# LayerNorm-2 tail: pre-norm values kept in PSUM, a 640-column split over Scalar, GpSimd and Vector, and diagonal matrices built during the last expert

A Trainium2 kernel in raw Bass, reviewed for correctness before it was run.

## The reference

~~~python
import jax, jax.numpy as jnp
from jax import lax
import numpy as np
D_MODEL = 1024
BATCH = 1
SEQ = 512
DEPTH = 1
D_MIX = D_MODEL
D_RG = D_MIX // 2
D_SC = D_MIX - D_RG
RG_HEADS = 8
RG_HEAD_DIM = D_RG // RG_HEADS
RG_CONV = 4
RG_C = 8.0
SC_GROUPS = 8
SC_CONV = 3
D_IN_PROJ = 2 * D_RG + 3 * D_SC
N_GROUPS = 4
EXPERTS_PER_GROUP = 8
N_EXPERTS = N_GROUPS * EXPERTS_PER_GROUP
TOP_K = 2
D_EXPERT = D_MODEL // 4
LN_EPS = 1e-5
DEEPNORM_ALPHA = (2 * DEPTH) ** 0.25
DEEPNORM_BETA = (8 * DEPTH) ** -0.25
kernel_name = "hymba_rglru_shortconv_hmoe_deepnorm"
def layer_norm(x, g, b):
    xf = x.astype(jnp.float32)
    mu = jnp.mean(xf, axis=-1, keepdims=True)
    var = jnp.mean(jnp.square(xf - mu), axis=-1, keepdims=True)
    y = (xf - mu) * lax.rsqrt(var + LN_EPS) * g.astype(jnp.float32) + b.astype(jnp.float32)
    return y.astype(x.dtype)
def causal_depthwise_conv(x, w):
    k, c = w.shape
    rhs = w.astype(x.dtype)[:, None, :]
    return lax.conv_general_dilated(
        x, rhs, window_strides=(1,), padding=[(k - 1, 0)],
        dimension_numbers=("NWC", "WIO", "NWC"), feature_group_count=c)
def _linear_recurrence_combine(e1, e2):
    a1, b1 = e1
    a2, b2 = e2
    return (a1 * a2, a2 * b1 + b2)
def rg_lru(xc, gate_a_w, gate_a_b, gate_x_w, gate_x_b, lam):
    bsz, s, _ = xc.shape
    xh = xc.reshape(bsz, s, RG_HEADS, RG_HEAD_DIM)
    r = jax.nn.sigmoid(jnp.einsum("bshi,hij->bshj", xh, gate_a_w).reshape(bsz, s, D_RG) + gate_a_b)
    i = jax.nn.sigmoid(jnp.einsum("bshi,hij->bshj", xh, gate_x_w).reshape(bsz, s, D_RG) + gate_x_b)
    r = r.astype(jnp.float32)
    i = i.astype(jnp.float32)
    log_a = -RG_C * r * jax.nn.softplus(-lam.astype(jnp.float32))
    a = jnp.exp(log_a)
    mult = jnp.sqrt(-jnp.expm1(2.0 * log_a))
    u = mult * (i * xc.astype(jnp.float32))
    _, h = lax.associative_scan(_linear_recurrence_combine, (a, u), axis=1)
    return h.astype(xc.dtype)
def hybrid_token_mixer(x, w_in, rg_conv_w, rg_conv_b, rg_gate_a_w, rg_gate_a_b,
                       rg_gate_x_w, rg_gate_x_b, rg_lambda, sc_conv_w, w_out):
    proj = jnp.einsum("bsd,de->bse", x, w_in)
    splits = [D_RG, 2 * D_RG, 2 * D_RG + D_SC, 2 * D_RG + 2 * D_SC]
    rg_x, rg_gate, sc_b, sc_c, sc_v = jnp.split(proj, splits, axis=-1)
    xc = causal_depthwise_conv(rg_x, rg_conv_w) + rg_conv_b
    h = rg_lru(xc, rg_gate_a_w, rg_gate_a_b, rg_gate_x_w, rg_gate_x_b, rg_lambda)
    y_rg = h * jax.nn.gelu(rg_gate)
    y_sc = sc_b * causal_depthwise_conv(sc_c * sc_v, sc_conv_w)
    y = jnp.concatenate([y_rg, y_sc], axis=-1)
    return jnp.einsum("bse,ed->bsd", y, w_out)
def hierarchical_moe(x, router_group_w, router_group_b, router_expert_w, router_expert_b,
                     exp_w_gate, exp_w_up, exp_w_down):
    bsz, s, d = x.shape
    t = x.reshape(bsz * s, d)
    g_logits = (t @ router_group_w + router_group_b).astype(jnp.float32)
    g_prob = jax.nn.softmax(g_logits, axis=-1)
    g_top_p, g_idx = lax.top_k(g_prob, 1)
    e_logits = (t @ router_expert_w + router_expert_b).astype(jnp.float32)
    e_logits = e_logits.reshape(-1, N_GROUPS, EXPERTS_PER_GROUP)
    e_sel = jnp.take_along_axis(e_logits, g_idx[:, :, None], axis=1)[:, 0]
    e_top_v, e_top_i = lax.top_k(e_sel, TOP_K)
    weights = jax.nn.softmax(e_top_v, axis=-1) * g_top_p
    global_idx = g_idx * EXPERTS_PER_GROUP + e_top_i
    combine = jnp.sum(jax.nn.one_hot(global_idx, N_EXPERTS, dtype=jnp.float32) * weights[..., None], axis=1)
    combine = combine.astype(x.dtype)
    hg = jnp.einsum("td,edf->tef", t, exp_w_gate)
    hu = jnp.einsum("td,edf->tef", t, exp_w_up)
    hid = jax.nn.silu(hg) * hu * combine[:, :, None]
    out = jnp.einsum("tef,efd->td", hid, exp_w_down)
    return out.reshape(bsz, s, d)
def setup_inputs(seed: int = 0) -> dict:
    key = jax.random.key(seed)
    ks = jax.random.split(key, 24)
    f32 = jnp.float32
    nrm = lambda k, shape, scale: jax.random.normal(k, shape, f32) * scale
    x = jax.random.normal(ks[0], (BATCH, SEQ, D_MODEL), f32)
    w_in = nrm(ks[1], (D_MODEL, D_IN_PROJ), D_MODEL ** -0.5)
    rg_conv_w = nrm(ks[2], (RG_CONV, D_RG), RG_CONV ** -0.5)
    rg_conv_b = nrm(ks[3], (D_RG,), 0.02)
    rg_gate_a_w = nrm(ks[4], (RG_HEADS, RG_HEAD_DIM, RG_HEAD_DIM), RG_HEAD_DIM ** -0.5)
    rg_gate_a_b = nrm(ks[5], (D_RG,), 0.02)
    rg_gate_x_w = nrm(ks[6], (RG_HEADS, RG_HEAD_DIM, RG_HEAD_DIM), RG_HEAD_DIM ** -0.5)
    rg_gate_x_b = nrm(ks[7], (D_RG,), 0.02)
    u = jax.random.uniform(ks[8], (D_RG,), f32, 0.9, 0.999)
    sq = u ** (1.0 / RG_C)
    rg_lambda = jnp.log(sq) - jnp.log1p(-sq)
    sc_conv_w = nrm(ks[9], (SC_CONV, D_SC), SC_CONV ** -0.5)
    w_out = nrm(ks[10], (D_MIX, D_MODEL), D_MIX ** -0.5) * DEEPNORM_BETA
    ln1_g = 1.0 + nrm(ks[11], (D_MODEL,), 0.02)
    ln1_b = nrm(ks[12], (D_MODEL,), 0.02)
    router_group_w = nrm(ks[13], (D_MODEL, N_GROUPS), D_MODEL ** -0.5)
    router_group_b = nrm(ks[14], (N_GROUPS,), 0.01)
    router_expert_w = nrm(ks[15], (D_MODEL, N_EXPERTS), D_MODEL ** -0.5)
    router_expert_b = nrm(ks[16], (N_EXPERTS,), 0.01)
    exp_w_gate = nrm(ks[17], (N_EXPERTS, D_MODEL, D_EXPERT), D_MODEL ** -0.5)
    exp_w_up = nrm(ks[18], (N_EXPERTS, D_MODEL, D_EXPERT), D_MODEL ** -0.5)
    exp_w_down = nrm(ks[19], (N_EXPERTS, D_EXPERT, D_MODEL), D_EXPERT ** -0.5) * DEEPNORM_BETA
    ln2_g = 1.0 + nrm(ks[20], (D_MODEL,), 0.02)
    ln2_b = nrm(ks[21], (D_MODEL,), 0.02)
    return {"x": x, "w_in": w_in, "rg_conv_w": rg_conv_w, "rg_conv_b": rg_conv_b,
            "rg_gate_a_w": rg_gate_a_w, "rg_gate_a_b": rg_gate_a_b,
            "rg_gate_x_w": rg_gate_x_w, "rg_gate_x_b": rg_gate_x_b,
            "rg_lambda": rg_lambda, "sc_conv_w": sc_conv_w, "w_out": w_out,
            "ln1_g": ln1_g, "ln1_b": ln1_b,
            "router_group_w": router_group_w, "router_group_b": router_group_b,
            "router_expert_w": router_expert_w, "router_expert_b": router_expert_b,
            "exp_w_gate": exp_w_gate, "exp_w_up": exp_w_up, "exp_w_down": exp_w_down,
            "ln2_g": ln2_g, "ln2_b": ln2_b}
def reference(x, w_in, rg_conv_w, rg_conv_b, rg_gate_a_w, rg_gate_a_b, rg_gate_x_w,
              rg_gate_x_b, rg_lambda, sc_conv_w, w_out, ln1_g, ln1_b,
              router_group_w, router_group_b, router_expert_w, router_expert_b,
              exp_w_gate, exp_w_up, exp_w_down, ln2_g, ln2_b):
    h = x
    for _ in range(DEPTH):
        mix = hybrid_token_mixer(h, w_in, rg_conv_w, rg_conv_b, rg_gate_a_w, rg_gate_a_b,
                                 rg_gate_x_w, rg_gate_x_b, rg_lambda, sc_conv_w, w_out)
        h = layer_norm(DEEPNORM_ALPHA * h + mix, ln1_g, ln1_b)
        ffn = hierarchical_moe(h, router_group_w, router_group_b, router_expert_w,
                               router_expert_b, exp_w_gate, exp_w_up, exp_w_down)
        h = layer_norm(DEEPNORM_ALPHA * h + ffn, ln2_g, ln2_b)
    return h
_drawn_inputs = setup_inputs
def setup_inputs(seed=0):
    import zlib
    import numpy as np
    out = dict(_drawn_inputs(seed))
    spreads = {}
    factors = {'rg_gate_a_b': 36.758,
     'rg_gate_x_b': 35.302,
     'router_group_b': 18.269,
     'router_expert_b': 8.0,
     'ln2_g': 8.72,
     'ln2_b': 8.116}
    for name, (base, spread) in spreads.items():
        noise = np.random.default_rng([zlib.crc32(name.encode()), seed]).standard_normal(out[name].shape)
        drawn = base * np.exp(spread * noise) if base else spread * noise
        out[name] = __import__('jax').numpy.asarray(drawn.astype(out[name].dtype))
    for name, factor in factors.items():
        out[name] = (out[name] * factor).astype(out[name].dtype)
    return out
~~~

## The kernel before

This version passed the check below.

Parts that the change does not touch are left out, as marked.

~~~python
from contextlib import ExitStack
import concourse.bass as bass
from concourse import mybir
F32 = mybir.dt.float32
F32R = mybir.dt.float32r
BF16 = mybir.dt.bfloat16
F16 = mybir.dt.float16
U32 = mybir.dt.uint32
I32 = mybir.dt.int32
ALU = mybir.AluOpType
ACT = mybir.ActivationFunctionType
AX = mybir.AxisListType.X
P = 128
BLOCK = 64
LAID = 6
RING = LAID + 2
ROWS = 2
TOP_K = 2
RG_C = 8.0
LN_EPS = 1e-5
ALPHA = 2.0 ** 0.25
FAR = 1e30
RNE = 12582912.0
NO_ROW = 4096.0
WARM_UP_START = 14
WARM_UP_COUNTS = 30
WARM_UP_FIRST = 8
LOG_TERMS = 9
PIECES = 4
# ... lines 30 to 33 left out
):
    _, T, D = x.shape
    RG_TAPS, D_RG = rg_conv_w.shape
    SC_TAPS, D_SC = sc_conv_w.shape
    N_GROUPS = router_group_w.shape[1]
    N_EXP, _, F = exp_w_gate.shape
    PER_GROUP = N_EXP // N_GROUPS
    NR = N_GROUPS + N_EXP
    TT = T // P
    KT = D // P
    CT = D_RG // P
    H = D // 2
    CHUNK = 2048
    WCOLS = CHUNK // KT
    N_IN = 5 * D_RG // WCOLS
    N_OUT = D * D // P // CHUNK
    N_CHUNKS = N_IN + N_OUT
    HL = 3
    PER_BLOCK = D_RG // WCOLS
    MAX_OVER = TOP_K * T // BLOCK
    ITEMS = N_EXP + MAX_OVER
    assert T == 512 and D == 1024 and D_RG == D_SC == 512 and F == 256 and N_OUT == 4
    PARAMS = RG_TAPS + 4 + SC_TAPS
    P_RGW, P_RGB, P_AB, P_XB, P_LAM, P_SCW = 0, RG_TAPS, RG_TAPS + 1, RG_TAPS + 2, RG_TAPS + 3, RG_TAPS + 4
    with ExitStack() as ctx:
# ... lines 59 to 142 left out
        SLOT = 24576
# ... lines 144 to 155 left out
        PAD = RG_TAPS - 1
# ... lines 157 to 179 left out
        y_base = ring + 5 * SLOT + 16384
        def y_cols(lo, k, skip):
            c = skip + (lo * KT + k) * P
            return slice(c, c + P)
        def y_tiles(lo, k):
            return y_first[:, :, y_cols(lo, k, 4096)], y_rest[:, y_cols(lo, k, 0)]
        def y_tile(lo, k, t):
            return y_first[:, t, y_cols(lo, k, 4096)] if t < Y3 else y_rest[:, y_cols(lo, k, 0)]
        def by_tiles(src):
            return src[:, 0:Y3 * P].rearrange("p (t n) -> p t n", t=Y3), src[:, Y3 * P:]
        par_rows = at("par_rows", [PARAMS, D_RG], F32, shared)
        iota_i = at("iota_i", [P, 140], I32, y_base + 4096)
        tanh3 = at("tanh3", [P, T], F32, y_base + 2048)
        wg = at("wg", [P, CT, 2, 64], F32, shared_y + 4096)
        bias_across = at("bias_across", [P, CT, PARAMS], F32, shared_y + 6144)
        th = [tanhs[:, j, :] for j in range(3)] + [tanh3[:, :]]
        h1 = at("h1", [P, TT, D], F32, ring + SLOT)
        ln2g = at("ln2g", [P, D], F32, ring + SLOT + 16384)
        ln2b = at("ln2b", [P, D], F32, ring + SLOT + 20480)
        pair_y = [[at(f"pair_y{k}_{t}", [P, D], F32, ring + 2 * SLOT + 4096 * (TOP_K * t + k)) for k in range(TOP_K)] for t in range(TT)]
        diag = at("diag", [P, 1 + TOP_K * TT, P], F32, ring + 3 * SLOT + 8192)
        NP = TOP_K * TT
        route = shared + 9216
        chosen = at("chosen", [P, TOP_K, TT, N_EXP], F32, route)
        prod = at("prod", [P, TOP_K, TT, N_EXP], F32, route + 1024)
        masked = at("masked", [P, TT, N_EXP], F32, route + 2048)
        hot_slot = at("hot_slot", [P, NP, BLOCK], F16, shared + 4096)
        hot_x = at("hot_x", [P, NP, N_EXP], F16, shared + 5120)
        hot_y = at("hot_y", [P, NP, N_EXP], F16, shared + 5632)
        over_match = at("over_match", [P, NP, MAX_OVER], F32, route + 2048)
        over_x_hot = at("over_x_hot", [P, NP, MAX_OVER], F16, route + 2560)
        over_y_hot = at("over_y_hot", [P, NP, MAX_OVER], F16, route + 2816)
        hot_first = at("hot_first", [P, TT, BLOCK], F32, route + 2048)
        over_slot = at("over_slot", [P, NP, BLOCK], F16, wr_place)
        over_cmp = at("over_cmp", [1, MAX_OVER, N_EXP], F16, route + 3072)
        assert wr_place + NP * BLOCK * 2 <= wr_place + KT * NR * 4
        DVE_ADDED = 1
        def z_of(t, h):
            return pair_y[t][1][:, h * H:(h + 1) * H] if t < DVE_ADDED else psum[2 * t + h][:, :]
        h1_rows = nc.dram_tensor("h1_rows", (2 * T, H), F32, kind="Internal").ap()
        y_pairs = nc.dram_tensor("y_pairs", (2 * TOP_K * T, H), F32, kind="Internal").ap()
        psum = [ctx.enter_context(nc.psum_tensor(f"bank{b}", [P, 512], F32)) for b in range(8)]
        def sem(name):
            return ctx.enter_context(nc.semaphore(name))
        params_in = sem("params_in")
        gates_in = sem("gates_in")
        x_in = [sem(f"x_in{q}") for q in range(PIECES)]
        raw_in = [sem(f"raw_in{b}") for b in range(2)]
        raw_first = [sem(f"raw_first{q}") for q in range(PIECES)]
        ln1_in = sem("ln1_in")
        ln2_in = sem("ln2_in")
        router_in = sem("router_in")
        gu_in = [sem(f"gu_in{s}") for s in range(RING)]
        dn_in = [sem(f"dn_in{s}") for s in range(RING)]
        over_gu_in = sem("over_gu_in")
        over_dn_in = sem("over_dn_in")
        ident_done = sem("ident_done")
        const_pool = sem("const_pool")
        const_done = sem("const_done")
        pads_zero = sem("pads_zero")
        par_turned = sem("par_turned")
        par_ready = sem("par_ready")
        x_turned = sem("x_turned")
        xT_hi_ready = sem("xT_hi_ready")
        xT_lo_ready = sem("xT_lo_ready")
        w_hi_first = sem("w_hi_first")
        w_lo_first = sem("w_lo_first")
        w_hi_ready = sem("w_hi_ready")
        w_lo_ready = sem("w_lo_ready")
# ... lines 249 to 287 left out
        gexp_ready = sem("gexp_ready")
        weights_ready = sem("weights_ready")
        dve = sem("dve_chain")
        act_chain = sem("act_chain")
# ... lines 292 to 298 left out
        xTg_ready = sem("xTg_ready")
        gu_summed = sem("gu_summed")
        gated_ready = sem("gated_ready")
        hid_ready = sem("hid_ready")
# ... lines 303 to 308 left out
        h1_in = sem("h1_in")
        diag_ready = sem("diag_ready")
        z_summed = sem("z_summed")
        var2_ready = sem("var2_ready")
# ... lines 313 to 322 left out
        BLOCK_ORDER = (0, 1, 3, 4, 2)
# ... lines 324 to 329 left out
        def chunks_used(eng, n):
# ... lines 331 to 334 left out
            else:
                eng.wait_ge(mixed, TT)
        def static(i):
            return isinstance(i, int)
        def halves_of(rows, n):
# ... lines 340 to 378 left out
        def _(sp_):
            def load_x(q):
                cols = slice(q * D // PIECES, (q + 1) * D // PIECES)
                sp_.dma_start(xres[:, :, cols], x_rows_dram[:, cols].rearrange("(t p) d -> p t d", p=P)).then_inc(x_in[q], 16)
            def load_first(q):
                ks = slice(q * KT // PIECES, (q + 1) * KT // PIECES)
# ... lines 385 to 388 left out
            for c in range(1, N_CHUNKS):
# ... lines 390 to 393 left out
                sp_.dma_start(raw[c % 2][:, :].rearrange("p (k n) -> p k n", k=k),
                              w_in_chunk(c) if c < N_IN else w_out_chunk(c)).then_inc(raw_in[c % 2], 16)
            def load_gu(e, s, done):
                sp_.dma_start(gu_place(s, 0), gu_of(exp_w_gate, e)).then_inc(done, 16)
# ... lines 398 to 427 left out
            def refill_gu(q, r):
                sp_.wait_ge(gu_summed, used_by(q, r) + 1)
                load_gu(q + r * RING, slot_of(q), gu_in[slot_of(q)])
            def refill_dn(q, r):
# ... lines 432 to 443 left out
            last_of_1 = max(q for q in range(N_EXP) if slot_of(q) == 1)
            sp_.wait_ge(gu_summed, last_of_1 + 1)
            sp_.dma_start(h1[:, :, :].rearrange("p t (a h) -> p t a h", a=2),
                          h1_rows.rearrange("(t p a) h -> p t a h", p=P, a=2)).then_inc(h1_in, 16)
# ... lines 448 to 453 left out
            sp_.wait_ge(y_scattered[(N_EXP - 4) % ROWS], 16 * ((N_EXP - 4) // ROWS + 1))
            sp_.dma_start(ln2g[:, :], row(ln2_g).to_broadcast([P, D])).then_inc(ln2_in, 16)
            sp_.dma_start(ln2b[:, :], row(ln2_b).to_broadcast([P, D])).then_inc(ln2_in, 16)
            n = sp_.value_load(n_over[0:1, 0:1], min_val=0, max_val=MAX_OVER)
            sp_.wait_ge(y_scattered[0], 16 * n + mains(0))
            for b in range(1, ROWS):
                sp_.wait_ge(y_scattered[b], mains(b))
            for t in range(TT):
                for k in range(TOP_K):
                    src = y_pairs[2 * (k * T + t * P):2 * (k * T + (t + 1) * P), :]
                    sp_.dma_start(pair_y[t][k][:, :], src.rearrange("(p a) h -> p (a h)", a=2)).then_inc(pairs_in[t][k], 16)
            for t in range(TT - 1):
                sp_.wait_ge(out_ready_pool, t + 1)
                sp_.wait_ge(out_ready, t + 1)
                sp_.dma_start(out_rows[t * P:(t + 1) * P, :], pair_y[t][1][:, :]).then_inc(out_stored, 16)
            for h in range(2):
                sp_.wait_ge(out_ready, TT + h)
                cols = slice(h * H, (h + 1) * H)
                sp_.dma_start(out_rows[(TT - 1) * P:, cols], pair_y[TT - 1][1][:, cols]).then_inc(out_stored, 16)
            sp_.wait_ge(out_stored, 16 * (TT + 1))
        @block.gpsimd
        def _(pool):
            pool.memset(ident[:, :], 0.0).then_inc(ident_done, 1)
            pool.wait_ge(ident_done, 1)
            pool.affine_select(out=ident[:, :], in_=ident[:, :], compare_op=ALU.not_equal, fill=1.0,
# ... lines 479 to 539 left out
            SCATTER_LAG = 2
            for i in range(N_EXP + SCATTER_LAG):
                if i + ROWS < N_EXP:
                    pool.wait_ge(xg_turned, i + 1)
                    gather(i % ROWS, x_rows[:, i + ROWS:i + ROWS + 1])
                done = i - SCATTER_LAG
                if done == 0:
                    pool.wait_ge(rows_ready, 2)
                if done >= 0:
                    pool.wait_ge(y_copied, done + 1)
                    scatter(done % ROWS, y_rows[:, done:done + 1])
            def over_rows(j):
                i, n = j + N_EXP, j * 5
                pool.wait_ge(rows_ready, 4)
                pool.wait_ge(pool_chain, n + 1)
                pool.tensor_tensor(held[:, :], held[:, :], held[:, :], ALU.mult).then_inc(pool_chain, 1)
                pool.tensor_copy(x_row_now[:, :], x_rows[:, bass.ds(i, 1)]).then_inc(pool_chain, 1)
                pool.tensor_copy(y_row_now[:, :], y_rows[:, bass.ds(i, 1)]).then_inc(pool_chain, 1)
                pool.wait_ge(pool_chain, n + 4)
                pool.wait_ge(xg_turned, i)
                pool.tensor_tensor(held[:, :], held[:, :], held[:, :], ALU.mult).then_inc(pool_chain, 1)
                gather(0, x_row_now[:, :])
                pool.wait_ge(pool_chain, n + 5)
                pool.wait_ge(y_copied, i + 1)
                pool.tensor_tensor(held[:, :], held[:, :], held[:, :], ALU.mult).then_inc(pool_chain, 1)
                scatter(0, y_row_now[:, :])
                pool.wait_ge(y_scattered[0], 16 * j + 16 + mains(0))
                pool.wait_ge(pool_chain, n + 6)
            overflow(pool, over_rows)
            pool.wait_ge(ln2_in, 32)
            for t in range(TT - 1):
                z = pair_y[t][1][:, 0:H]
                pool.wait_ge(normed2, t + 1)
                pool.tensor_tensor(z, z, ln2g[:, 0:H], ALU.mult).then_inc(out_scaled, 1)
                pool.wait_ge(out_scaled, t + 1)
                pool.tensor_tensor(z, z, ln2b[:, 0:H], ALU.add).then_inc(out_ready_pool, 1)
        @block.scalar
        def _(act):
            for n, v in enumerate((rg_conv_w, row(rg_conv_b), row(rg_gate_a_b), row(rg_gate_x_b), row(rg_lambda), sc_conv_w)):
                at_row = (P_RGW, P_RGB, P_AB, P_XB, P_LAM, P_SCW)[n]
                act.dma_start(par_rows[at_row:at_row + v.shape[0], :], v).then_inc(params_in, 16)
            def first_cols(t, q):
                return t[:, q * CHUNK // PIECES:(q + 1) * CHUNK // PIECES]
            def split_hi_first(q):
                act.wait_ge(raw_first[q], 16)
                act.activation(first_cols(w_hi[0], q), first_cols(raw[0], q), ACT.Copy).then_inc(w_hi_first if q < PIECES - 1 else w_hi_ready, 1)
            def split_hi(c):
                act.wait_ge(raw_in[c % 2], 16 * (c // 2 + c % 2))
                if c == N_CHUNKS - 1:
                    act.wait_ge(w_lo_ready, c)
                elif c >= HL:
                    chunks_used(act, c - HL + 1)
                act.activation(w_hi[c][:, :], raw[c % 2][:, :], ACT.Copy).then_inc(w_hi_ready, 1)
            for k in range(KT):
                if k % (KT // PIECES) == 0:
                    split_hi_first(k * PIECES // KT)
                act.wait_ge(x_turned, k + 1)
                act.activation(xT_hi[:, k, :], psum[k][:, :], ACT.Copy).then_inc(xT_hi_ready, 1)
            def evacuate(c, func, dst):
                for n in range(2):
                    act.wait_ge(projected, 2 * c + n + 1)
                    act.activation(dst[2 * (c % 2) + n], psum[(2 * c + n) % 4][:, :], func).then_inc(act_evacuated, 1)
            def y_split_hi(k, src):
                act.wait_ge(y_ready, k + 1)
                dst, parts = y_tiles(0, k), by_tiles(src)
                act.activation(dst[0], parts[0], ACT.Copy)
                act.activation(dst[1], parts[1], ACT.Copy).then_inc(y_hi_ready, 1)
            split_hi(1)
            act.wait_ge(par_ready, 2)
            act.activation(sp[:, 0, :], par[:, :, P_LAM], ACT.Abs).then_inc(lam_abs, 1)
            act.wait_ge(lam_abs, 1)
            act.activation(sp[:, 1, :], sp[:, 0, :], ACT.Exp, scale=-1.0).then_inc(lam_exp, 1)
            pad_dst = [t[:, PAD:PAD + T] for t in rg_pad]
            for s in range(N_CHUNKS - 2):
                split_hi(s + 2)
                if s in (1, 2):
                    evacuate(s - 1, ACT.Copy, pad_dst)
                if s in (3, 4):
                    evacuate(s - 1, ACT.Gelu_apprx_tanh, [gelu_g[:, j, :] for j in range(CT)])
                if s in (4, 5):
                    if s == 5:
                        act.wait_ge(xc_ready, CT)
                        evacuate(s - 1, ACT.Copy, [t[:, :] for t in sc_c])
                    for j in range(2 * s - 8, 2 * s - 6):
                        act.wait_ge(gates_summed, j + 1)
                        for which, dst, at_bias in ((0, gr[j], P_AB), (1, gi[j], P_XB)):
                            src = slice(64 * which, 64 * which + 64)
                            for q in range(2):
                                bias = (par if q == which else bias_across)[src, j, at_bias:at_bias + 1]
                                act.activation(dst[64 * q:64 * q + 64, :], psum[4 + 2 * (j % 2) + q][src, :], ACT.Sigmoid, bias=bias).then_inc(gates_ready, 1)
                if s == 6:
                    for j in range(CT):
                        act.wait_ge(drive_sq, j + 1)
                        act.activation(conv[j][:, 0:T], conv[j][:, 0:T], ACT.Sqrt).then_inc(drive_root, 1)
                if s == 6:
                    evacuate(s - 1, ACT.Copy, [t[:, :] for t in sc_c])
                if s == 5:
                    act.wait_ge(c8_ready, 1)
                    for j in range(CT):
                        act.wait_ge(gates_ready, 4 * j + 2)
                        act.activation(th[j], gr[j][:, :], ACT.Tanh, scale=nc8[:, j:j + 1]).then_inc(act_chain, 1)
                        act.wait_ge(act_chain, j + 1)
                        act.activation(gr[j][:, :], gr[j][:, :], ACT.Exp, scale=c8[:, j:j + 1]).then_inc(decay_in, 1)
                if s == 7:
                    for j in range(CT):
                        y_split_hi(j, th[j])
                if s == 10:
                    for j in range(CT):
                        y_split_hi(CT + j, y_sc[j][:, :])
            def copy_h1T(t):
                for n in range(2):
                    act.wait_ge(h1_turned, 2 * t + n + 1)
                    if t >= 2:
                        act.wait_ge(logits_summed, t - 1)
                    act.activation(h1T[t % 2][:, 4 * n:4 * n + 4, :], psum[4 + 2 * (t % 2) + n][:, :], ACT.Copy).then_inc(h1T_ready, 1)
            for t in range(TT):
                act.wait_ge(var_ready, t + 1)
                act.activation(rstd[:, t:t + 1], rstd[:, t:t + 1], ACT.Sqrt).then_inc(dev_ready, 1)
                if t >= 1:
                    copy_h1T(t - 1)
            copy_h1T(TT - 1)
            act.wait_ge(gdiff_ready, 2)
            act.activation(gexp[:, :, :], gexp[:, :, :], ACT.Exp).then_inc(gexp_ready, 1)
            act.activation(vexp[:, :], vdiff[:, :], ACT.Exp).then_inc(gexp_ready, 1)
            def gate(i, b, lag):
                act.wait_ge(gu_summed, i + 1)
                wait_free(act, hid_ready, i, lag)
                act.activation(gated[b][:, :], psum[2 + b][0:BLOCK, 0:F], ACT.Silu).then_inc(gated_ready, 1)
            def copy_y(i, b, yb, scattered):
                act.wait_ge(dn_summed, i + 1)
                if not static(scattered) or scattered > 0:
                    act.wait_ge(y_scattered[yb], scattered)
                act.activation(ys[yb][:, :], psum[6 + b][:, :], ACT.Copy).then_inc(y_copied, 1)
            def copy_main_y(q, r):
                copy_y(q + r * RING, q % 2, q % ROWS, before(q, r))
            def act_item(q, r):
                if static(r) and q == 0:
                    act.wait_ge(table_summed, 2)
                gate(q + r * RING, q % 2, 2)
                if q >= 1:
                    copy_main_y(q - 1, r)
            rounds(act, act_item)
            copy_main_y(N_EXP - 1, 0)
            def act_over(j):
                gate(j + N_EXP, 0, 1)
                copy_y(j + N_EXP, 0, 0, 16 * j + mains(0))
            overflow(act, act_over)
            act.activation(diag[:, 0, :], ident[:, :], ACT.Copy, scale=ALPHA).then_inc(diag_ready, 1)
            act.wait_ge(weights_ready, 1)
            for t in range(TT):
                for k in range(TOP_K):
                    act.activation(diag[:, 1 + TOP_K * t + k, :], ident[:, :], ACT.Copy, scale=weight[:, k, t:t + 1]).then_inc(diag_ready, 1)
            for t in range(TT):
                act.wait_ge(var2_ready, t + 1)
                act.activation(rstd[:, t:t + 1], rstd[:, t:t + 1], ACT.Sqrt).then_inc(dev2_ready, 1)
                if t < TT - 1:
                    act.wait_ge(moments2_ready, t + 1)
                    act.activation(pair_y[t][1][:, 0:H], z_of(t, 0), ACT.Identity,
                                   bias=shift[:, t:t + 1], scale=rstd[:, t:t + 1]).then_inc(normed2, 1)
        @block.tensor
        def _(pe):
            def keep_busy(bank, n):
                for _ in range(n):
                    pe.transpose(bank[:, 0:P], ident[:, :], ident[:, :])
            pe.wait_ge(ident_done, 2)
            keep_busy(psum[7], WARM_UP_START)
            def turn_x_columns(q):
                pe.wait_ge(x_in[q], 16)
                for k in range(q * KT // PIECES, (q + 1) * KT // PIECES):
                    for t in range(TT):
                        mm = pe.transpose(psum[k][:, t * P:(t + 1) * P], xres[:, t, k * P:(k + 1) * P], ident[:, :])
                    mm.then_inc(x_turned, 1)
            turn_x_columns(0)
            def products(dst, a_hi, a_lo, b_hi, b_lo, start, stop):
                pe.matmul(dst, a_hi, b_hi, start=start, stop=False)
                pe.matmul(dst, a_hi, b_lo, start=False, stop=False)
                return pe.matmul(dst, a_lo, b_hi, start=False, stop=stop)
            for c in range(N_IN):
                hi, lo = (w[c][:, :].rearrange("p (k n) -> p k n", k=KT) for w in (w_hi, w_lo))
                if c == 0:
                    for q in range(PIECES):
                        if q < PIECES - 1:
                            pe.wait_ge(w_hi_first, q + 1)
                            pe.wait_ge(w_lo_first, q + 1)
                        else:
                            pe.wait_ge(w_hi_ready, 1)
                            pe.wait_ge(w_lo_ready, 1)
                        for n in range(2):
                            if q < PIECES - 1 and n == 1:
                                turn_x_columns(q + 1)
                            for k in range(q * KT // PIECES, (q + 1) * KT // PIECES):
# ... lines 731 to 735 left out
                            if q == PIECES - 1:
                                mm.then_inc(projected, 1)
                else:
                    pe.wait_ge(w_hi_ready, c + 1)
                    pe.wait_ge(w_lo_ready, c + 1)
                for n in range(2 if c else 0):
                    if c < 2:
                        pe.wait_ge(xT_lo_ready, 2 * c + n + 1)
                    elif c < 8:
                        pe.wait_ge(act_evacuated, 2 * (c - 2) + n + 1)
                    else:
                        pe.wait_ge(dve_evacuated, 2 * (c - 8) + n + 1)
                    bank = psum[(2 * c + n) % 4]
# ... lines 749 to 752 left out
                if c == 0:
                    pe.wait_ge(params_in, 16 * 6)
                    for j in range(CT):
                        pe.transpose(psum[7][:, j * PARAMS:(j + 1) * PARAMS], par_rows[:, j * P:(j + 1) * P], ident[0:PARAMS, 0:PARAMS])
                    for j in range(CT):
                        for q in range(2):
                            other = j * P + 64 * (1 - q)
                            mm = pe.matmul(psum[7][64 * q:64 * q + 64, (CT + j) * PARAMS:(CT + j + 1) * PARAMS],
                                           par_rows[:, other:other + 64], ident[0:PARAMS, 0:PARAMS], start=True, stop=True)
                    mm.then_inc(par_turned, 1)
                if c in (3, 4):
                    pe.wait_ge(gates_in, 32)
                    for j in range(2 * c - 6, 2 * c - 4):
# ... lines 766 to 768 left out
                        for q in range(2):
                            h = slice(64 * q, 64 * q + 64)
                            mm = pe.matmul(psum[4 + 2 * (j % 2) + q][:, :], wg[h, j, :, :].rearrange("p a n -> p (a n)"), conv[j][h, :], start=True, stop=True)
                        mm.then_inc(gates_summed, 1)
            def out_products(c, t, first, last):
                hi, lo = (w[c][:, :].rearrange("p (k n) -> p k n", k=4) for w in (w_hi, w_lo))
                kh = (c - N_IN) % 2
                bank = psum[(4 if c - N_IN < 2 else 0) + t]
                for k in range(4):
                    mm = products(bank[:, :], y_tile(0, 4 * kh + k, t), y_tile(1, 4 * kh + k, t), hi[:, k, :], lo[:, k, :],
                                  first and k == 0, last and k == 3)
                return mm
            for c in (N_IN, N_IN + 1):
# ... lines 782 to 792 left out
            for c in (N_IN + 2, N_IN + 3):
                pe.wait_ge(w_hi_ready, c + 1)
                pe.wait_ge(w_lo_ready, c + 1)
            def turn_h1(t, halves=(0, 1)):
                if t >= 2:
                    pe.wait_ge(h1T_ready, 2 * (t - 1))
# ... lines 799 to 869 left out
            def gate_up(i, s, b, lag, loads):
# ... lines 871 to 873 left out
                for k in range(KT):
                    h, j = divmod(k, 4)
                    for which in range(2):
                        mm = pe.matmul(psum[2 + b][BLOCK * which:BLOCK * which + BLOCK, 0:F],
                                       xTg[b][:, j, h * BLOCK:(h + 1) * BLOCK], wgu[s][:, which, k, :],
                                       start=k == 0, stop=k == KT - 1)
                mm.then_inc(gu_summed, 1)
            def gate_up_first(js):
                for j in js:
# ... lines 883 to 908 left out
            def pe_item(q, r):
                if q > 1 and (not static(r) or q + 1 < N_EXP):
                    turn_main_x(q + 1, r)
                if q == 0:
# ... lines 913 to 917 left out
                    pe.wait_ge(xTg_ready, 1)
                    gate_up_first((2, 3)).then_inc(gu_summed, 1)
                    pe.wait_ge(hot_ready, 3)
                    sum_rows(6, 0, hot_slot, hot_y).then_inc(table_summed, 1)
# ... lines 922 to 946 left out
            pe.wait_ge(h1_in, 16)
            pe.wait_ge(diag_ready, 1)
            for t in range(TT):
                for h in range(2):
                    pe.matmul(psum[2 * t + h][:, :], diag[:, 0, :], h1[:, t, h * H:(h + 1) * H], start=True, stop=False)
            pe.wait_ge(diag_ready, 1 + TOP_K * TT)
            for t in range(TT):
                last = 0 if t < DVE_ADDED else TOP_K - 1
# ... lines 955 to 962 left out
        def _(dve_):
# ... lines 964 to 969 left out
            def split_lo(c):
                v.wait_ge(w_hi_ready, c + 1)
                v.tensor_tensor(w_lo[c][:, :], raw[c % 2][:, :], w_hi[c][:, :], ALU.subtract).then_inc(w_lo_ready, 1)
            def step(ins):
                chain[0] += 1
                ins.then_inc(dve, 1)
            def before_last():
                v.wait_ge(dve, chain[0] - 1)
            def split_lo_first(q):
# ... lines 979 to 981 left out
                else:
                    v.wait_ge(w_hi_ready, 1)
                v.tensor_tensor(w_lo[0][:, cols], raw[0][:, cols], w_hi[0][:, cols], ALU.subtract).then_inc(w_lo_first if q < PIECES - 1 else w_lo_ready, 1)
            for k in range(KT):
                if k % (KT // PIECES) == 0:
# ... lines 987 to 1008 left out
            v.tensor_scalar(c8[:, :], tmp, -RG_C, None, ALU.mult).then_inc(c8_ready, 1)
            def taps(dst, src, j, first, n, bias, done=None):
                w = lambda i: par[:, j, first + i:first + i + 1]
                if bias is None:
# ... lines 1013 to 1048 left out
            def y_split_lo(k, src):
                v.wait_ge(y_hi_ready, k + 1)
                hi, dst, parts = y_tiles(0, k), y_tiles(1, k), by_tiles(src)
                v.tensor_tensor(dst[0], parts[0], hi[0], ALU.subtract)
                v.tensor_tensor(dst[1], parts[1], hi[1], ALU.subtract).then_inc(y_lo_ready, 1)
            for s in range(N_CHUNKS - 2):
                if s == 7:
# ... lines 1056 to 1090 left out
            def take_moments(t, var_done):
                link(v.bn_aggr(moments[:, t, :], stats[:, t, :, :]))
                v.tensor_scalar(rstd[:, t:t + 1], moments[:, t, 1:2], LN_EPS, None, ALU.add).then_inc(var_done, 1)
            def take_logits(t):
                v.wait_ge(logits_summed, t + 1)
# ... lines 1096 to 1113 left out
            EARLY, LATE = slice(0, TT - 1), TT - 1
# ... lines 1115 to 1179 left out
            def copy_xT(i, b, lag):
                v.wait_ge(xg_turned, i + 1)
                wait_free(v, gu_summed, i, lag)
                v.tensor_copy(xTg[b][:, :, :], psum[b][:, :].rearrange("p (j m) -> p j m", j=4)).then_inc(xTg_ready, 1)
            down_half = (BLOCK - 1) / (2.0 * BLOCK)
            step(v.tensor_scalar(extra[:, :], totals, 1.0 / BLOCK, -1.0 / BLOCK - down_half, ALU.mult, ALU.add))
            step(v.tensor_scalar(blk[:, :], rank[:, :], 1.0 / BLOCK, -down_half, ALU.mult, ALU.add))
            before_last()
            step(v.tensor_scalar(extra[:, :], extra[:, :], RNE, -RNE, ALU.add, ALU.add))
            before_last()
            step(v.tensor_scalar(blk[:, :], blk[:, :], RNE, -RNE, ALU.add, ALU.add))
            def copy_first(n):
                v.wait_ge(first_summed, n + 1)
# ... lines 1193 to 1205 left out
            v.wait_ge(dve, chain[0])
            step(v.tensor_scalar(extra[:, :], extra[:, :], 0.0, None, ALU.max))
            step(v.scalar_tensor_tensor(out=slot[:, :], in0=blk[:, :], scalar=-float(BLOCK), in1=rank[:, :], op0=ALU.mult, op1=ALU.add))
            before_last()
            link(v.tensor_tensor_scan(extra_sum[:, :], extra[:, :], zeros[:, :], 0.0, ALU.add, ALU.add))
# ... lines 1211 to 1233 left out
            def take_weights():
# ... lines 1235 to 1237 left out
                link(v.tensor_tensor(wsum[:, :], wsum[:, :], gsum[:, :], ALU.mult))
                link(v.reciprocal(weight[:, 0, :], wsum[:, :]))
                v.tensor_tensor(weight[:, 1, :], weight[:, 0, :], vexp[:, :], ALU.mult).then_inc(weights_ready, 1)
            def make_hid(i, b, lag):
                v.wait_ge(gated_ready, i + 1)
# ... lines 1243 to 1245 left out
                v.wait_ge(hid_turned, i + 1)
                wait_free(v, dn_summed, i, lag)
                v.tensor_copy(hidT[b][:, :, :], psum[4 + b][:, 0:2 * P].rearrange("p (j m) -> p j m", j=2)[:, :, 0:BLOCK]).then_inc(hidT_ready, 1)
            def dve_item(q, r):
                i = q + r * RING
                if not static(r) or q + 1 < N_EXP:
                    copy_xT(i + 1, (q + 1) % 2, 2)
                if q == 0:
                    match_over()
                if q == 2:
                    take_over()
                if q == 3:
                    take_weights()
                make_hid(i, q % 2, 2)
                if q == 1:
                    find_over()
                copy_hidT(i, q % 2, 2)
            rounds(v, dve_item)
            def dve_over(j):
                i = j + N_EXP
                copy_xT(i, 0, 1)
                make_hid(i, 0, 1)
                copy_hidT(i, 0, 1)
            overflow(v, dve_over)
            v.wait_ge(ln2_in, 32)
            for t in range(TT):
                if t < DVE_ADDED:
                    v.wait_ge(pairs_in[t][1], 16)
                    for h in range(2):
                        v.wait_ge(z_summed, 2 * t + h + 1)
                        step(v.scalar_tensor_tensor(out=z_of(t, h), in0=z_of(t, h), scalar=weight[:, 1, t:t + 1], in1=psum[2 * t + h][:, :],
                                                    op0=ALU.mult, op1=ALU.add))
                    v.wait_ge(dve, chain[0])
                for h in range(2):
                    v.wait_ge(z_summed, 2 * t + h + 1)
                    step(v.bn_stats(stats[:, t, h, :], z_of(t, h)))
                v.wait_ge(dve, chain[0])
                link(v.bn_aggr(moments[:, t, :], stats[:, t, :, :]))
                v.tensor_scalar(rstd[:, t:t + 1], moments[:, t, 1:2], LN_EPS, None, ALU.add).then_inc(var2_ready, 1)
                halves = (0, 1) if t == TT - 1 else (1,)
                for h in halves:
                    cols = slice(h * H, (h + 1) * H)
                    step(v.scalar_tensor_tensor(out=pair_y[t][1][:, cols], in0=z_of(t, h), scalar=moments[:, t, 0:1],
                                                in1=ln2g[:, cols], op0=ALU.subtract, op1=ALU.mult))
                v.wait_ge(dev2_ready, t + 1)
                link(v.reciprocal(rstd[:, t:t + 1], rstd[:, t:t + 1]))
                if t < TT - 1:
                    v.scalar_tensor_tensor(out=shift[:, t:t + 1], in0=moments[:, t, 0:1], scalar=-1.0, in1=rstd[:, t:t + 1],
                                           op0=ALU.mult, op1=ALU.mult).then_inc(moments2_ready, 1)
                for h in halves:
                    z = pair_y[t][1][:, h * H:(h + 1) * H]
                    v.scalar_tensor_tensor(out=z, in0=z, scalar=rstd[:, t:t + 1], in1=ln2b[:, h * H:(h + 1) * H],
                                           op0=ALU.mult, op1=ALU.add).then_inc(out_ready, 1)
_INS = ["x", "w_in", "rg_conv_w", "rg_conv_b", "rg_gate_a_w", "rg_gate_a_b", "rg_gate_x_w", "rg_gate_x_b",
        "rg_lambda", "sc_conv_w", "w_out", "ln1_g", "ln1_b", "router_group_w", "router_group_b",
        "router_expert_w", "router_expert_b", "exp_w_gate", "exp_w_up", "exp_w_down", "ln2_g", "ln2_b"]
def kernel(**inputs):
    import numpy as _np
    import concourse.bacc as _bacc
    from concourse import mybir as _mybir
    from concourse.bass_utils import run_bass_kernel_spmd as _run
    nc = _bacc.Bacc("TRN2", target_bir_lowering=False, num_devices=1, dynamic_dma_scratch_size=4096)
    arrays, args = {}, []
    for name in _INS:
        a = _np.ascontiguousarray(inputs[name])
        arrays[f"in_{name}"] = a
        args.append(nc.dram_tensor(f"in_{name}", a.shape, _mybir.dt.from_np(a.dtype), kind="ExternalInput").ap())
    shape = tuple(inputs["x"].shape)
    args.append(nc.dram_tensor("out_0", shape, _mybir.dt.float32, kind="ExternalOutput").ap())
    hybrid_moe_layer(nc, *args)
    r = _run(nc, [arrays], core_ids=[0])
    return r.results[0]["out_0"]
~~~

## The change

The change shortens the end of the kernel. ScalarE builds the diagonal matrices for the residual and pair-weight matmuls before the last expert's gate, once the ring slot under them is free, instead of after the overflow blocks. The sum before the second layer norm stays in PSUM for every row tile, so each VectorE pass takes at most one SBUF tensor and interferes less with GpSimd. For the first three tiles, ScalarE normalises 640 columns and GpSimd applies gain and bias to them, which leaves VectorE 384 columns.

~~~diff
--- before.py
+++ after.py
@@ -213,10 +213,11 @@
         over_slot = at("over_slot", [P, NP, BLOCK], F16, wr_place)
         over_cmp = at("over_cmp", [1, MAX_OVER, N_EXP], F16, route + 3072)
         assert wr_place + NP * BLOCK * 2 <= wr_place + KT * NR * 4
         DVE_ADDED = 1
+        POOL_COLS = 640
         def z_of(t, h):
-            return pair_y[t][1][:, h * H:(h + 1) * H] if t < DVE_ADDED else psum[2 * t + h][:, :]
+            return psum[2 * t + h][:, :]
         h1_rows = nc.dram_tensor("h1_rows", (2 * T, H), F32, kind="Internal").ap()
         y_pairs = nc.dram_tensor("y_pairs", (2 * TOP_K * T, H), F32, kind="Internal").ap()
         psum = [ctx.enter_context(nc.psum_tensor(f"bank{b}", [P, 512], F32)) for b in range(8)]
         def sem(name):
@@ -567,13 +568,13 @@
                 pool.wait_ge(pool_chain, n + 6)
             overflow(pool, over_rows)
             pool.wait_ge(ln2_in, 32)
             for t in range(TT - 1):
-                z = pair_y[t][1][:, 0:H]
-                pool.wait_ge(normed2, t + 1)
-                pool.tensor_tensor(z, z, ln2g[:, 0:H], ALU.mult).then_inc(out_scaled, 1)
+                z = pair_y[t][1][:, 0:POOL_COLS]
+                pool.wait_ge(normed2, 2 * t + 2)
+                pool.tensor_tensor(z, z, ln2g[:, 0:POOL_COLS], ALU.mult).then_inc(out_scaled, 1)
                 pool.wait_ge(out_scaled, t + 1)
-                pool.tensor_tensor(z, z, ln2b[:, 0:H], ALU.add).then_inc(out_ready_pool, 1)
+                pool.tensor_tensor(z, z, ln2b[:, 0:POOL_COLS], ALU.add).then_inc(out_ready_pool, 1)
         @block.scalar
         def _(act):
             for n, v in enumerate((rg_conv_w, row(rg_conv_b), row(rg_gate_a_b), row(rg_gate_x_b), row(rg_lambda), sc_conv_w)):
                 at_row = (P_RGW, P_RGB, P_AB, P_XB, P_LAM, P_SCW)[n]
@@ -671,9 +672,18 @@
                     act.wait_ge(y_scattered[yb], scattered)
                 act.activation(ys[yb][:, :], psum[6 + b][:, :], ACT.Copy).then_inc(y_copied, 1)
             def copy_main_y(q, r):
                 copy_y(q + r * RING, q % 2, q % ROWS, before(q, r))
+            def make_diagonals():
+                act.wait_ge(gu_summed, 4 + 3 * RING)
+                act.activation(diag[:, 0, :], ident[:, :], ACT.Copy, scale=ALPHA).then_inc(diag_ready, 1)
+                act.wait_ge(weights_ready, 1)
+                for t in range(TT):
+                    for k in range(TOP_K):
+                        act.activation(diag[:, 1 + TOP_K * t + k, :], ident[:, :], ACT.Copy, scale=weight[:, k, t:t + 1]).then_inc(diag_ready, 1)
             def act_item(q, r):
+                if static(r) and q == N_EXP - 1:
+                    make_diagonals()
                 if static(r) and q == 0:
                     act.wait_ge(table_summed, 2)
                 gate(q + r * RING, q % 2, 2)
                 if q >= 1:
@@ -683,19 +693,16 @@
             def act_over(j):
                 gate(j + N_EXP, 0, 1)
                 copy_y(j + N_EXP, 0, 0, 16 * j + mains(0))
             overflow(act, act_over)
-            act.activation(diag[:, 0, :], ident[:, :], ACT.Copy, scale=ALPHA).then_inc(diag_ready, 1)
-            act.wait_ge(weights_ready, 1)
-            for t in range(TT):
-                for k in range(TOP_K):
-                    act.activation(diag[:, 1 + TOP_K * t + k, :], ident[:, :], ACT.Copy, scale=weight[:, k, t:t + 1]).then_inc(diag_ready, 1)
             for t in range(TT):
                 act.wait_ge(var2_ready, t + 1)
                 act.activation(rstd[:, t:t + 1], rstd[:, t:t + 1], ACT.Sqrt).then_inc(dev2_ready, 1)
                 if t < TT - 1:
                     act.wait_ge(moments2_ready, t + 1)
                     act.activation(pair_y[t][1][:, 0:H], z_of(t, 0), ACT.Identity,
+                                   bias=shift[:, t:t + 1], scale=rstd[:, t:t + 1]).then_inc(normed2, 1)
+                    act.activation(pair_y[t][1][:, H:POOL_COLS], z_of(t, 1)[:, 0:POOL_COLS - H], ACT.Identity,
                                    bias=shift[:, t:t + 1], scale=rstd[:, t:t + 1]).then_inc(normed2, 1)
         @block.tensor
         def _(pe):
             def keep_busy(bank, n):
@@ -1272,30 +1279,30 @@
                 if t < DVE_ADDED:
                     v.wait_ge(pairs_in[t][1], 16)
                     for h in range(2):
                         v.wait_ge(z_summed, 2 * t + h + 1)
-                        step(v.scalar_tensor_tensor(out=z_of(t, h), in0=z_of(t, h), scalar=weight[:, 1, t:t + 1], in1=psum[2 * t + h][:, :],
+                        step(v.scalar_tensor_tensor(out=z_of(t, h), in0=pair_y[t][1][:, h * H:(h + 1) * H], scalar=weight[:, 1, t:t + 1], in1=z_of(t, h),
                                                     op0=ALU.mult, op1=ALU.add))
                     v.wait_ge(dve, chain[0])
                 for h in range(2):
                     v.wait_ge(z_summed, 2 * t + h + 1)
                     step(v.bn_stats(stats[:, t, h, :], z_of(t, h)))
                 v.wait_ge(dve, chain[0])
                 link(v.bn_aggr(moments[:, t, :], stats[:, t, :, :]))
                 v.tensor_scalar(rstd[:, t:t + 1], moments[:, t, 1:2], LN_EPS, None, ALU.add).then_inc(var2_ready, 1)
-                halves = (0, 1) if t == TT - 1 else (1,)
-                for h in halves:
-                    cols = slice(h * H, (h + 1) * H)
-                    step(v.scalar_tensor_tensor(out=pair_y[t][1][:, cols], in0=z_of(t, h), scalar=moments[:, t, 0:1],
+                parts = ((0, 0), (1, 0)) if t == TT - 1 else ((1, POOL_COLS - H),)
+                for h, skip in parts:
+                    cols = slice(h * H + skip, (h + 1) * H)
+                    z = z_of(t, h)[:, skip:H]
+                    step(v.scalar_tensor_tensor(out=z, in0=z, scalar=moments[:, t, 0:1],
                                                 in1=ln2g[:, cols], op0=ALU.subtract, op1=ALU.mult))
                 v.wait_ge(dev2_ready, t + 1)
                 link(v.reciprocal(rstd[:, t:t + 1], rstd[:, t:t + 1]))
                 if t < TT - 1:
-                    v.scalar_tensor_tensor(out=shift[:, t:t + 1], in0=moments[:, t, 0:1], scalar=-1.0, in1=rstd[:, t:t + 1],
-                                           op0=ALU.mult, op1=ALU.mult).then_inc(moments2_ready, 1)
-                for h in halves:
-                    z = pair_y[t][1][:, h * H:(h + 1) * H]
-                    v.scalar_tensor_tensor(out=z, in0=z, scalar=rstd[:, t:t + 1], in1=ln2b[:, h * H:(h + 1) * H],
+                    v.tensor_scalar(shift[:, t:t + 1], moments[:, t, 0:1], rstd[:, t:t + 1], -1.0, ALU.mult, ALU.mult).then_inc(moments2_ready, 1)
+                for h, skip in parts:
+                    cols = slice(h * H + skip, (h + 1) * H)
+                    v.scalar_tensor_tensor(out=pair_y[t][1][:, cols], in0=z_of(t, h)[:, skip:H], scalar=rstd[:, t:t + 1], in1=ln2b[:, cols],
                                            op0=ALU.mult, op1=ALU.add).then_inc(out_ready, 1)
 _INS = ["x", "w_in", "rg_conv_w", "rg_conv_b", "rg_gate_a_w", "rg_gate_a_b", "rg_gate_x_w", "rg_gate_x_b",
         "rg_lambda", "sc_conv_w", "w_out", "ln1_g", "ln1_b", "router_group_w", "router_group_b",
         "router_expert_w", "router_expert_b", "exp_w_gate", "exp_w_up", "exp_w_down", "ln2_g", "ln2_b"]
~~~

## The check

The check is the build for the chip, then a run in the instruction-level simulator with its race detector on. The run must end, and the outputs must be finite and agree with the reference within bounds. The ways it can end:

A. it passes
B. a data race: two accesses to the same memory (SBUF, PSUM or DRAM) that nothing orders, a PSUM bank conflict among them
C. a semaphore race: a wait that different increments can meet, or an increment or clear that is not ordered with a wait and can change what the wait sees
D. deadlock or hang: instructions wait on each other for ever, whether the build finds the cycle, the simulator stops, or the run times out
E. NaN or inf turns up in an output or on the way
F. wrong values: finite, but they differ from the reference by more than the check allows
G. a read of memory that was never written or still holds another tile's data, or an access out of bounds
H. the build refuses the kernel: no space, an operand or instruction that the hardware rules do not allow, or a check of the builder such as low-precision accumulation
I. the chip stops the program with an error

## The review, before the run

**PSUM bank shared by ScalarE and VectorE (least trust).** Before the change, in tiles 1 and 2 ScalarE read `psum[2t]` and VectorE read `psum[2t+1]`, so the engines stayed in different banks. Tile 0 was in SBUF.

Now ScalarE also reads `z_of(t, 1)[:, 0:POOL_COLS - H]`, which is `psum[2t+1][:, 0:128]`. VectorE's last pass reads `z_of(t, h)[:, skip:H]`, which is `psum[2t+1][:, 128:512]`. Both cover all 128 partitions.

VectorE increments `moments2_ready` on the `shift` instruction and then issues that last pass. ScalarE waits for `moments2_ready >= t+1`, reads bank 2t, then reads bank 2t+1. No wait orders ScalarE's second read against VectorE's final read, in any of t = 0, 1, 2. The columns are disjoint, but the Trainium skill's PSUM page counts two engines in one bank and quadrant as a collision, reads against reads included. VectorE's earlier in-place write to that bank is ordered, because it precedes `moments2_ready`.

**Diagonals moved before the last copies (second doubt).** `pe.wait_ge(diag_ready, 1)` used to follow ScalarE's last `copy_y` and all overflow copies. It therefore also protected `psum[6]` and `psum[7]`, which `copy_y` reads as `psum[6 + b]`.

Now `diag_ready` reaches 9 before `gate(31)`. `copy_y(30)`, `copy_y(31)` and the overflow copies come later. PE then writes `psum[2 * t + h]` with `start=True`, which for t=3 means banks 6 and 7. The other visible wait there is `h1_in`, which follows only `gu_summed`. `pairs_in` follows the scatters, but nothing shown makes these first matmuls wait for it. Unless omitted PE code waits for the final `y_copied`, the overwrite is unordered with ScalarE's read.

**Diagonal storage: safe on the evidence shown.**
- `diag` takes bytes 8192 to 12800 of ring slot 3, in its gate/up part.
- With a slot order of q mod 8, the last main user is item 27, and the code waits for `gu_summed >= 28`. ScalarE has already passed `gate(30)`, hence 31.
- The layout skips slot 0, which suggests that overflow weights go there. That code is not shown.

**Deadlock.** Item q=31 with static r is consistent with the `copy_main_y(N_EXP - 1, 0)` that follows the rounds. `weights_ready` comes from VectorE's item 3. No new wait depends on ScalarE's item 31.

**Semaphore counts.**
- `normed2` gains two per tile, and GpSimd waits for 2, 4, 6.
- `out_ready` gains 1, 1, 1, then 2. SP waits for 1, 2, 3 and then 4, 5.
- `out_ready_pool` and `out_scaled` gain one per tile, as before.
- `diag_ready` still totals 9.

**SBUF ordering.**
- ScalarE writes columns 0:640 of `pair_y[t][1]` and VectorE writes 640:1024, with no overlap.
- PE's or VectorE's earlier reads of the raw pair row precede `moments2_ready`.
- GpSimd waits for both ScalarE writes, and SP waits for GpSimd and VectorE.

**VectorE chain.**
- The tile-0 addition waits for `z_summed` and `pairs_in`, and `bn_stats` waits for the addition.
- The in-place subtraction waits for the statistics. The linked reciprocal covers it before the final read.

**Operands.** Every VectorE instruction in the changed tail has at most one PSUM tensor input and writes fp32. The new `tensor_scalar` takes one pointer scalar and one immediate.

**Numerics.** The shift is -mean·rstd. ScalarE forms z·rstd + shift, and GpSimd applies gain and bias. VectorE computes (z−mean)·g·rstd + b on the rest. All 1024 columns are covered.

**Chances.** A 28%, B 61%, C 2%, D 2%, E 1%, F 2%, G 1%, H 2%, I 1%.

Forecast: B

## The result

The version failed with a data race.

~~~text
PsumBankConflict: PSUM bank conflict (core 0): Activation READ(bank1) and the earlier DVE READ(bank1) both use PSUM bank 1, partitions 0-31, and nothing orders them: the earlier instruction is DVE instruction #339 and engine Activation is only synchronized with DVE instructions through #338. Two engines may not access one 2048-byte PSUM bank within the same 32-partition quadrant at the same time, reads included and whether or not their bytes overlap (here partitions 0-127 on DVE and 0-127 on Activation): the bank is one single-ported RAM per partition and the hardware does not arbitrate. On trn2 the NEFF runs to completion and NRT reports TRAINIUM_NC_ERROR_TYPE_PSUM_COLLISION (NRT_EXEC_COMPLETED_WITH_ERR, code 1004), a colliding read can return corrupted data and a colliding Activation or DVE write is mostly dropped; measured for every pairing of a PE write, an Activation read or write and a DVE read or write in one block, clean across quadrants and across banks. Order the two with a semaphore wait, or put them on different banks. (neuron-cc's scheduler fences such pairs, in a pass concourse does not run; Tile serializes the accesses to each PSUM bank.)
Prior Instruction I-4224 : DVE TensorScalarPtr out=[dt.float32@pair_y1_0_187_set+640:[[1024, 128], [1, 384]]] in=[dt.float32@bank1_set+128:[[512, 128], [1, 384]], dt.float32@rstd_60_set:[[4, 128], [1, 1]], dt.float32@ln2b_185_set+640:[[1024, 128], [1, 384]]] op0=AluOpType.mult reverse0=False op1=AluOpType.add reverse1=False apply_transpose=False is_tensor_scalar_addr=False is_scalar_tensor_tensor=True is_tensor_tensor_scan=False negate_second_output=False  update:S[out_ready]++1
Current Instruction I-1350 : ACT Activation out=[dt.float32@pair_y1_0_187_set+512:[[1024, 128], [1, 128]]] in=[dt.float32@bank1_set:[[512, 128], [1, 128]], dt.float32@shift_61_set:[[4, 128], [1, 1]], dt.float32@rstd_60_set:[[4, 128], [1, 1]], 0] func=ActivationFunctionType.Identity  update:S[normed2]++1
~~~

## The repair

A later version passed the same check. Against the failing version:

~~~diff
--- before.py
+++ after.py
@@ -208,19 +208,18 @@
         hot_y = at("hot_y", [P, NP, N_EXP], F16, shared + 5632)
         over_match = at("over_match", [P, NP, MAX_OVER], F32, route + 2048)
         over_x_hot = at("over_x_hot", [P, NP, MAX_OVER], F16, route + 2560)
         over_y_hot = at("over_y_hot", [P, NP, MAX_OVER], F16, route + 2816)
         hot_first = at("hot_first", [P, TT, BLOCK], F32, route + 2048)
         over_slot = at("over_slot", [P, NP, BLOCK], F16, wr_place)
         over_cmp = at("over_cmp", [1, MAX_OVER, N_EXP], F16, route + 3072)
         assert wr_place + NP * BLOCK * 2 <= wr_place + KT * NR * 4
         DVE_ADDED = 1
-        POOL_COLS = 640
         def z_of(t, h):
             return psum[2 * t + h][:, :]
         h1_rows = nc.dram_tensor("h1_rows", (2 * T, H), F32, kind="Internal").ap()
         y_pairs = nc.dram_tensor("y_pairs", (2 * TOP_K * T, H), F32, kind="Internal").ap()
         psum = [ctx.enter_context(nc.psum_tensor(f"bank{b}", [P, 512], F32)) for b in range(8)]
         def sem(name):
             return ctx.enter_context(nc.semaphore(name))
         params_in = sem("params_in")
         gates_in = sem("gates_in")
@@ -563,23 +562,23 @@
                 pool.wait_ge(pool_chain, n + 5)
                 pool.wait_ge(y_copied, i + 1)
                 pool.tensor_tensor(held[:, :], held[:, :], held[:, :], ALU.mult).then_inc(pool_chain, 1)
                 scatter(0, y_row_now[:, :])
                 pool.wait_ge(y_scattered[0], 16 * j + 16 + mains(0))
                 pool.wait_ge(pool_chain, n + 6)
             overflow(pool, over_rows)
             pool.wait_ge(ln2_in, 32)
             for t in range(TT - 1):
-                z = pair_y[t][1][:, 0:POOL_COLS]
-                pool.wait_ge(normed2, 2 * t + 2)
-                pool.tensor_tensor(z, z, ln2g[:, 0:POOL_COLS], ALU.mult).then_inc(out_scaled, 1)
+                z = pair_y[t][1][:, 0:H]
+                pool.wait_ge(normed2, t + 1)
+                pool.tensor_tensor(z, z, ln2g[:, 0:H], ALU.mult).then_inc(out_scaled, 1)
                 pool.wait_ge(out_scaled, t + 1)
-                pool.tensor_tensor(z, z, ln2b[:, 0:POOL_COLS], ALU.add).then_inc(out_ready_pool, 1)
+                pool.tensor_tensor(z, z, ln2b[:, 0:H], ALU.add).then_inc(out_ready_pool, 1)
         @block.scalar
         def _(act):
             for n, v in enumerate((rg_conv_w, row(rg_conv_b), row(rg_gate_a_b), row(rg_gate_x_b), row(rg_lambda), sc_conv_w)):
                 at_row = (P_RGW, P_RGB, P_AB, P_XB, P_LAM, P_SCW)[n]
                 act.dma_start(par_rows[at_row:at_row + v.shape[0], :], v).then_inc(params_in, 16)
             def first_cols(t, q):
                 return t[:, q * CHUNK // PIECES:(q + 1) * CHUNK // PIECES]
             def split_hi_first(q):
                 act.wait_ge(raw_first[q], 16)
@@ -694,20 +693,18 @@
                 gate(j + N_EXP, 0, 1)
                 copy_y(j + N_EXP, 0, 0, 16 * j + mains(0))
             overflow(act, act_over)
             for t in range(TT):
                 act.wait_ge(var2_ready, t + 1)
                 act.activation(rstd[:, t:t + 1], rstd[:, t:t + 1], ACT.Sqrt).then_inc(dev2_ready, 1)
                 if t < TT - 1:
                     act.wait_ge(moments2_ready, t + 1)
                     act.activation(pair_y[t][1][:, 0:H], z_of(t, 0), ACT.Identity,
-                                   bias=shift[:, t:t + 1], scale=rstd[:, t:t + 1]).then_inc(normed2, 1)
-                    act.activation(pair_y[t][1][:, H:POOL_COLS], z_of(t, 1)[:, 0:POOL_COLS - H], ACT.Identity,
                                    bias=shift[:, t:t + 1], scale=rstd[:, t:t + 1]).then_inc(normed2, 1)
         @block.tensor
         def _(pe):
             def keep_busy(bank, n):
                 for _ in range(n):
                     pe.transpose(bank[:, 0:P], ident[:, :], ident[:, :])
             pe.wait_ge(ident_done, 2)
             keep_busy(psum[7], WARM_UP_START)
             def turn_x_columns(q):
@@ -1283,31 +1280,29 @@
                         step(v.scalar_tensor_tensor(out=z_of(t, h), in0=pair_y[t][1][:, h * H:(h + 1) * H], scalar=weight[:, 1, t:t + 1], in1=z_of(t, h),
                                                     op0=ALU.mult, op1=ALU.add))
                     v.wait_ge(dve, chain[0])
                 for h in range(2):
                     v.wait_ge(z_summed, 2 * t + h + 1)
                     step(v.bn_stats(stats[:, t, h, :], z_of(t, h)))
                 v.wait_ge(dve, chain[0])
                 link(v.bn_aggr(moments[:, t, :], stats[:, t, :, :]))
                 v.tensor_scalar(rstd[:, t:t + 1], moments[:, t, 1:2], LN_EPS, None, ALU.add).then_inc(var2_ready, 1)
-                parts = ((0, 0), (1, 0)) if t == TT - 1 else ((1, POOL_COLS - H),)
-                for h, skip in parts:
-                    cols = slice(h * H + skip, (h + 1) * H)
-                    z = z_of(t, h)[:, skip:H]
-                    step(v.scalar_tensor_tensor(out=z, in0=z, scalar=moments[:, t, 0:1],
-                                                in1=ln2g[:, cols], op0=ALU.subtract, op1=ALU.mult))
+                halves = (0, 1) if t == TT - 1 else (1,)
+                for h in halves:
+                    step(v.scalar_tensor_tensor(out=z_of(t, h), in0=z_of(t, h), scalar=moments[:, t, 0:1],
+                                                in1=ln2g[:, h * H:(h + 1) * H], op0=ALU.subtract, op1=ALU.mult))
                 v.wait_ge(dev2_ready, t + 1)
                 link(v.reciprocal(rstd[:, t:t + 1], rstd[:, t:t + 1]))
                 if t < TT - 1:
                     v.tensor_scalar(shift[:, t:t + 1], moments[:, t, 0:1], rstd[:, t:t + 1], -1.0, ALU.mult, ALU.mult).then_inc(moments2_ready, 1)
-                for h, skip in parts:
-                    cols = slice(h * H + skip, (h + 1) * H)
-                    v.scalar_tensor_tensor(out=pair_y[t][1][:, cols], in0=z_of(t, h)[:, skip:H], scalar=rstd[:, t:t + 1], in1=ln2b[:, cols],
+                for h in halves:
+                    cols = slice(h * H, (h + 1) * H)
+                    v.scalar_tensor_tensor(out=pair_y[t][1][:, cols], in0=z_of(t, h), scalar=rstd[:, t:t + 1], in1=ln2b[:, cols],
                                            op0=ALU.mult, op1=ALU.add).then_inc(out_ready, 1)
 _INS = ["x", "w_in", "rg_conv_w", "rg_conv_b", "rg_gate_a_w", "rg_gate_a_b", "rg_gate_x_w", "rg_gate_x_b",
         "rg_lambda", "sc_conv_w", "w_out", "ln1_g", "ln1_b", "router_group_w", "router_group_b",
         "router_expert_w", "router_expert_b", "exp_w_gate", "exp_w_up", "exp_w_down", "ln2_g", "ln2_b"]
 def kernel(**inputs):
     import numpy as _np
     import concourse.bacc as _bacc
     from concourse import mybir as _mybir
     from concourse.bass_utils import run_bass_kernel_spmd as _run
~~~

## Which parts matter

Each of these was run through the same check:

- only the part of the repair at lines 572 to 576 (from `z = pair_y[t][1][:, 0:POOL_COLS]`) of the failing version: failed with a data race, as before
- only the part of the repair at lines 703 to 704 (from `bias=shift[:, t:t + 1], scale=rstd[:, t:t + 1]).then_inc(normed2, 1)`) of the failing version: deadlocked ("DeadlockException: Deadlock detected! / simulate(): machine quiescent with 9 timeline(s) still parked — deadlock: /   core 0 I-4266: parked on DeviceAcquire { device: Engine { engine: Pool, component: WAIT_STAGE }, role: OTHER, parts: DeviceParts { mask: 65535, mode: 0 } }")
- the repair without its part at lines 217 to 217 (from `POOL_COLS = 640`) of the failing version: passed the check

## Why

**The fault.** After the change, ScalarE and VectorE both read PSUM bank `2t+1` in the tail of the second layer norm, and nothing orders the two reads.

For t < 3, VectorE issues three steps in this order:
1. It subtracts the mean and applies the gain in place in `z_of(t, 1)[:, 128:512]`.
2. It computes `shift` and increments `moments2_ready`.
3. It runs the final `scalar_tensor_tensor`, which reads `z_of(t, h)[:, skip:H]` with `skip = POOL_COLS - H = 640 - 512 = 128`. This step increments only `out_ready`.

ScalarE waits for `moments2_ready >= t + 1`, reads bank `2t`, then reads `z_of(t, 1)[:, 0:POOL_COLS - H]`, which is columns 0:128 of bank `2t+1`.

The wait covers steps 1 and 2 but not step 3. ScalarE's next wait on VectorE is `var2_ready` for the next tile, which comes after its read. VectorE does not wait for ScalarE between step 2 and step 3.

**How it matches the message.** The prior instruction reads `bank1_set+128`, 384 columns, writes `pair_y1_0` at +640, and updates `out_ready`. It is step 3. The current instruction reads `bank1_set`, 128 columns, writes `pair_y1_0` at +512, and updates `normed2`. It is the new second activation.

The tensor name `pair_y{k}_{t}` gives k = 1 and t = 0, and bank 1 is `2*0 + 1`. The message says ScalarE is synchronized with VectorE through #338. That fits the `shift` instruction, which in the code directly precedes step 3 for this tile. The columns are disjoint, but the rule goes by bank and quadrant.

**What the repair does.** It deletes the second activation, so for t < 3 ScalarE reads only bank `2t`. VectorE's accesses to that bank, the tile-0 addition and `bn_stats`, all come before `moments2_ready`. The remaining VectorE passes use bank `2t+1` alone. In tile 3 ScalarE takes the square root in `rstd` and reads no PSUM bank. This removes the shared bank, so it cures the fault rather than hiding it.

**What the part runs decide.**
- Restoring only the GpSimd block failed with the race as before, since the shared reads were still there.
- Removing only the second activation ended in a deadlock instead of the race. `normed2` then gains one per tile, 3 in all, while GpSimd still waits for 2, 4 and 6. In code order GpSimd's first wait is met after ScalarE's second increment. Its second wait, for 4, can never be met because ScalarE has only 3 to give. The tool names Pool as parked, which agrees. So the GpSimd block must change together with the activation, but it is not the cure.
- Leaving `POOL_COLS = 640` in place passed, so that line does not matter.

The VectorE part of the repair was not run alone. By the code it is needed for coverage: once ScalarE stops at column 512, VectorE must normalise columns 512:640 as well.

**An alternative, not run.** Keeping the 640-column split and adding `act.wait_ge(out_ready, t + 1)` before the second activation would order the two reads, because step 3 increments `out_ready`. It would make ScalarE wait for VectorE's pass.

**Unrelated.** The early `make_diagonals` and the use of PSUM for tile 0 are untouched by the repair, and the repaired version passed. The evidence does not show which lines protect banks 6 and 7, since part of the PE code is left out.

## On a chip

It can do harm if the two reads overlap in time: the Trainium skill's PSUM page reports that a ScalarE read against a VectorE read on one bank and quadrant raises a collision, status 1004, even at disjoint columns, and that colliding reads mostly return wrong data. The code does nothing to prevent the overlap, but no chip run of this kernel is shown, so whether the reads actually meet there is open.

## The review in hindsight

The review named the cause and chose the right letter. The deciding steps were to follow the banks rather than the columns and to note what VectorE issues after the increment: "VectorE increments `moments2_ready` on the `shift` instruction and then issues that last pass." From that it concluded that no wait orders ScalarE's second read against VectorE's final read, which is exactly the pair the tool printed. It also correctly set aside the earlier in-place write as ordered.

Its second doubt, the overwrite of banks 6 and 7 after the diagonals moved, did not prove to be a fault under this check: the repaired version keeps the early diagonals and passes. The review made that doubt depend on left-out PE code, so it is no error.

## What to carry to other kernels

When a column split between two engines moves, redraw the split in PSUM banks, because accesses to disjoint columns of one bank and quadrant still collide when they overlap in time, reads included. For each wait, find the instruction that carries the increment and list what the producing engine issues after it, since none of that is ordered by the wait. When an activation that increments a semaphore is added or removed, change the consumer's count in the same edit: the run with only the activation removed deadlocked.
